# A change to a kernel

A Trainium2 kernel in raw Bass. Each change is traced through the code before it is run; then its result is given, and at the end why.

## The inputs

From the reference program:

~~~python
D_MODEL = 2048
BATCH = 1
SEQ = 512
DEPTH = 1
DEC_BATCH = 8
DEC_SEQ = 4
PAST_LEN = 4096
PAGE_SIZE = 128
MIX_A = D_MODEL // 2
MIX_B = D_MODEL - MIX_A
GDN_HEADS = 8
GDN_DK = MIX_A // GDN_HEADS
GDN_DV = MIX_A // GDN_HEADS
QK_W = GDN_HEADS * GDN_DK
QKV_W = 2 * QK_W + GDN_HEADS * GDN_DV
CONV_W = 4
CHUNK = 64
POOL_WINDOWS = (2, 4, 8, 16)
POOL_GROUPS = len(POOL_WINDOWS)
POOL_CH = MIX_B // POOL_GROUPS
POOL_BUF = max(POOL_WINDOWS) - 1
N_MEM = 256
X_HEADS = 4
X_HEAD_DIM = D_MODEL // X_HEADS
EPS = 1e-6
COL_ZA = QKV_W
COL_A = COL_ZA + GDN_HEADS * GDN_DV
COL_B = COL_A + GDN_HEADS
COL_U = COL_B + GDN_HEADS
COL_ZB = COL_U + MIX_B
IN_COLS = COL_ZB + MIX_B
kernel_name = "hymba_gdn_pool_memxattn_step"
_drawn_inputs = setup_inputs
def setup_inputs(seed: int = 0) -> dict:
    key = jax.random.key(seed)
    ks = jax.random.split(key, 26)
    f32 = jnp.float32
    n_l = DEPTH
    def nrm(k, shape, scale):
        return jax.random.normal(k, shape, f32) * scale
    def gain(k, shape):
        return 1.0 + 0.02 * jax.random.normal(k, shape, f32)
    dt = jnp.exp(jax.random.uniform(ks[11], (n_l, GDN_HEADS), f32, math.log(1e-3), math.log(1e-1)))
    dt_bias = dt + jnp.log(-jnp.expm1(-dt))
    a_log = jnp.log(jax.random.uniform(ks[12], (n_l, GDN_HEADS), f32, 1.0, 16.0))
    return {
        "x_prompt": nrm(ks[0], (BATCH, SEQ, D_MODEL), 1.0),
        "x_sample": nrm(ks[1], (DEC_BATCH, DEC_SEQ, D_MODEL), 1.0),
        "mem_prompt": nrm(ks[2], (BATCH, N_MEM, D_MODEL), 1.0),
        "cache_mem_k": nrm(ks[3], (n_l, DEC_BATCH, N_MEM, X_HEADS, X_HEAD_DIM), 1.0),
        "cache_mem_v": nrm(ks[4], (n_l, DEC_BATCH, N_MEM, X_HEADS, X_HEAD_DIM), 1.0),
        "state_delta": nrm(ks[5], (n_l, DEC_BATCH, GDN_HEADS, GDN_DK, GDN_DV), 0.1),
        "state_conv": nrm(ks[6], (n_l, DEC_BATCH, CONV_W - 1, QKV_W), 1.0),
        "state_pool": nrm(ks[7], (n_l, DEC_BATCH, POOL_BUF, MIX_B), 1.0),
        "norm_mix": gain(ks[8], (n_l, D_MODEL)),
        "w_in": nrm(ks[9], (n_l, D_MODEL, IN_COLS), D_MODEL ** -0.5),
        "conv_w": nrm(ks[10], (n_l, CONV_W, QKV_W), CONV_W ** -0.5),
        "a_log": a_log,
        "dt_bias": dt_bias,
        "gdn_norm": gain(ks[13], (n_l, GDN_DV)),
        "pool_w": nrm(ks[14], (n_l, POOL_GROUPS, POOL_CH, POOL_CH), POOL_CH ** -0.5),
        "pool_scale": gain(ks[15], (n_l, MIX_B)),
        "w_out": nrm(ks[16], (n_l, D_MODEL, D_MODEL), D_MODEL ** -0.5),
        "norm_mem": gain(ks[17], (n_l, D_MODEL)),
        "norm_cross": gain(ks[18], (n_l, D_MODEL)),
        "w_cq": nrm(ks[19], (n_l, D_MODEL, D_MODEL), D_MODEL ** -0.5),
        "w_ck": nrm(ks[20], (n_l, D_MODEL, D_MODEL), D_MODEL ** -0.5),
        "w_cv": nrm(ks[21], (n_l, D_MODEL, D_MODEL), D_MODEL ** -0.5),
        "w_co": nrm(ks[22], (n_l, D_MODEL, D_MODEL), D_MODEL ** -0.5),
        "norm_final": gain(ks[23], (D_MODEL,)),
    }
def setup_inputs(seed=0):
    import zlib
    import numpy as np
    out = dict(_drawn_inputs(seed))
    spreads = {}
    factors = {'gdn_norm': 7.543,
     'pool_scale': 8.0,
     'norm_mem': 2.824,
     'norm_cross': 8.0,
     'norm_final': 2.868}
    for name, (base, spread) in spreads.items():
        noise = np.random.default_rng([zlib.crc32(name.encode()), seed]).standard_normal(out[name].shape)
        drawn = base * np.exp(spread * noise) if base else spread * noise
        out[name] = jnp.asarray(drawn.astype(out[name].dtype))
    for name, factor in factors.items():
        out[name] = (out[name] * factor).astype(out[name].dtype)
    return out
~~~

## The kernel

This version passes the check below. Parts that the changes do not touch are left out, as marked.

~~~python
from contextlib import ExitStack
import numpy as np
import concourse.bass as bass
from concourse import mybir
F32 = mybir.dt.float32
F32R = mybir.dt.float32r
ALU = mybir.AluOpType
ACT = mybir.ActivationFunctionType
AX_X = mybir.AxisListType.X
P = 128
D = 2048
KT = D // P
# ... lines 13 to 15 left out
TOK = SEQ + NS
HALF = TOK // 2
HEADS = 8
# ... lines 19 to 60 left out
def constants():
# ... lines 62 to 76 left out
    for g, w in enumerate(WINDOWS):
        c[:, C_INV + 16 * g:C_INV + 16 * g + 16] = 1.0 / np.minimum(w, np.arange(16) + 1)
    c[:, C_EPS] = EPS
    c[:, C_LNQ] = -0.5 * np.log(P)
    c[:, C_REQ:] = (np.arange(NS)[None, :] // NT == np.arange(NB)[:, None]).reshape(1, NB * NS)
    return c
class Reused:
    def __init__(self, sem, left_at):
        self.sem, self.left_at = sem, left_at
    def at(self, v):
        return v + self.left_at
class Tiles:
    def __init__(self, wait, run):
        self.wait, self.run = wait, run
def build(nc, t):
    with ExitStack() as ctx:
        ARENA, ARENA_END = 16512, 229344
        def sem(name):
            return ctx.enter_context(nc.semaphore(name))
        def put(name, shape, dtype, at):
            return nc.alloc_sbuf_tensor_at(name, [P] + list(shape), dtype, offset=ARENA + 4 * at)
        def area(start, end):
            pos = [start]
            def take(name, shape, dtype=F32):
                n = int(np.prod(shape))
                o = put(name, shape, dtype, pos[0])
                pos[0] += -(-n // 8) * 8
                assert pos[0] <= end, (name, pos[0], end)
                return o
            take.pos = pos
            return take
        M_RAW = 0
        M_HIGH = M_RAW + 4 * D
        M_A = M_HIGH + 2 * D
        M_B = M_A + 2 * KT * TOK
        M_C = M_B + KT * TOK
        M_END = (ARENA_END - ARENA) // 32 * 8
        raw = [put(f"w_raw{i}", [KT, P], F32, M_RAW + i * D) for i in range(4)]
        low = [put(f"w_low{i}", [KT, P], F32R, M_RAW + i * D) for i in range(4)]
        high = [put(f"w_high{i}", [KT, P], F32R, M_HIGH + i * D) for i in range(2)]
        raw_wide = [put(f"w_raw_wide{i}", [KW, 512], F32, M_RAW + i * D) for i in range(4)]
        low_wide = [put(f"w_low_wide{i}", [KW, 512], F32R, M_RAW + i * D) for i in range(4)]
        high_wide = [put(f"w_high_wide{i}", [KW, 512], F32R, M_HIGH + i * D) for i in range(2)]
        a_hi = put("a_hi", [KT, TOK], F32R, M_A)
        a_lo = put("a_lo", [KT, TOK], F32R, M_A + KT * TOK)
        keep = area(M_C, M_END)
        cst = keep("cst", [NCONST])
        gain = keep("gain", [NGAIN])
        convw = keep("convw", [4, 3, HEADS])
        cols = keep("cols", [4, 5, HEADS])
        stat = keep("stat", [16])
        M_W = keep.pos[0]
        M_HIMIX = M_END - KT * TOK
        M_DELTA = M_W + 3400
        M_ROWS = M_END - 576
        ident = cst[:, C_ID:C_ID + P]
        ones = cst[:, C_ONE:C_ONE + P]
        eps_col = cst[:, C_EPS:C_EPS + 1]
        pj = ctx.enter_context(nc.psum_tensor("pj", [P, 4, 512], F32))
        dk = ctx.enter_context(nc.psum_tensor("dk", [P, 4, 512], F32))
        xT_d = nc.dram_tensor("xT_scratch", [KT, P, TOK], F32, kind="Internal").ap()
        x2T_d = nc.dram_tensor("x2T_scratch", [KT, P, TOK], F32, kind="Internal").ap()
        kT_d = nc.dram_tensor("kT_scratch", [KT, P, MEM], F32, kind="Internal").ap()
        row_d = nc.dram_tensor("row_scratch", [2, HEADS, TOK], F32, kind="Internal").ap()
        def at_least(eng, s, v):
            if not (isinstance(v, int) and v <= 0):
                if isinstance(s, Reused):
                    eng.wait_ge(s.sem, s.at(v))
                else:
                    eng.wait_ge(s, v)
        w_loaded = [sem(f"w_loaded{i}") for i in range(4)]
# ... lines 148 to 153 stand in the diff
        COUNT = {"mem": 8, "head": 8, "pool": 4, "out": 4, "cq": 4, "co": 4}
        w_in, w_out, w_cq, w_ck, w_cv, w_co = (t[n].rearrange("o (k p) n -> p (o k) n", p=P)
                                               for n in ("w_in", "w_out", "w_cq", "w_ck", "w_cv", "w_co"))
        def source(stage, j, q, v=False):
            if stage == "mem":
                return (w_cv if v else w_ck)[:, KW * q:KW * q + KW, bass.ds((j - 4 if v else j) * 512, 512)]
            if stage == "head":
                return w_in[:, :, bass.ds(j * P + q * MIX, P)]
            if stage == "pool":
                return w_in[:, :, bass.ds(j * 256 + (COL_ZB if q < 2 else COL_U) + (q % 2) * P, P)]
            return {"out": w_out, "cq": w_cq, "co": w_co}[stage][:, :, bass.ds(j * 512 + q * P, P)]
        def load_ahead(sp, stage, j, q, v=False):
            n = FIRST[stage] + j
            if q == 0:
                src = source(stage, j, 3, v)
            elif isinstance(j, int) and j + 1 == COUNT[stage]:
                if stage == "co":
                    return
                src = source(STAGES[STAGES.index(stage) + 1], 0, q - 1)
            else:
                src = source(stage, j + 1, q - 1, v or (isinstance(j, int) and j == 3))
            at_least(sp, tile_done, 4 * n + q)
            wide = stage == "mem" and not (j + 1 == COUNT[stage] and q > 0)
            dst = (raw_wide if wide else raw)[(q + 3) % 4]
            sp.dma_start(dst[:], src).then_inc(w_loaded[(q + 3) % 4], 16)
        def is_mem(n):
            return isinstance(n, int) and n < FIRST["head"]
        def cast_high(act, stage, j, q):
            n = FIRST[stage] + j + q // 4
            q = q % 4
# ... lines 184 to 190 stand in the diff
            n = FIRST[stage] + j + q // 4
            q = q % 4
            if isinstance(n, int) and 4 * n >= NTILE:
                return
            dve.wait_ge(hi_cast, 4 * n + q + 1)
            lo, w, hi = (low_wide, raw_wide, high_wide) if is_mem(n) else (low, raw, high)
            dve.tensor_tensor(lo[q][:], w[q][:], hi[q % 2][:].bitcast(F32), ALU.subtract).then_inc(lo_split, 1)
# ... lines 198 to 219 stand in the diff
            return pj[:, 2 * (q % 2):2 * (q % 2) + 2, 0:HALF] if n_tok == TOK else pj[:, 2 * (q % 2), 0:n_tok]
        def halves(x):
            return x.rearrange("p (b n) -> p b n", b=2)
        hm_hi = put("hm_hi", [KT, MEM], F32R, M_B)
        hm_lo = put("hm_lo", [KT, MEM], F32R, M_B + KT * MEM)
        vrow = put("vrow", [2, P], F32, M_A)
        scrow = put("scrow", [QKV], F32, M_W)
        sct = put("sct", [3, HEADS, NB, 3], F32, M_END - 3 * HEADS * NB * 3)
        take = area(M_W, M_END - 576)
        xin = [take(f"xin{i}", [D]) for i in range(2)]
        xst = take("xst", [D])
        xsm = put("xsm", [D], F32, M_A + KT * TOK)
        xts = take("xts", [KT, P])
        kts = take("kts", [4, MEM])
        mst = take("mst", [2, 512])
        const_loaded, vec_loaded, vec_turned, vec_ready = (sem(n) for n in (
            "const_loaded", "vec_loaded", "vec_turned", "vec_ready"))
        x_loaded, squared, rooted, inverted, x_scaled = (sem(n) for n in (
            "x_loaded", "squared", "rooted", "inverted", "x_scaled"))
        x_turned = sem("x_turned")
        x_high = sem("x_high")
        x_bank = sem("x_bank")
        xts_stored, kts_stored, m_turned, kts_ready, mst_stored = (sem(n) for n in (
            "xts_stored", "kts_stored", "m_turned", "kts_ready", "mst_stored"))
        mem1_loaded = sem("mem1_loaded")
        MEM_GROUPS, KEY_GROUPS = 8, 4
        def banks_before(n):
            return 0 if n == 0 else 8 * (n - 1)
        def x_stats(act, n, src, rows):
            if n == 1:
                act.wait_ge(mem1_loaded, 16)
            else:
                act.wait_ge(x_loaded, 16 * max(n, 1))
            xs, o = (xsm, 4) if n == 1 else (xst, 0)
            if n != 1:
                at_least(act, x_turned, banks_before(n))
            act.activation(xs[0:rows, :], src[0:rows, :], ACT.Square,
                           accum_out=stat[0:rows, o:o + 1]).then_inc(squared, 1)
            act.wait_ge(squared, n + 1)
            if n == 0:
                act.wait_ge(const_loaded, 16)
            act.activation(stat[0:rows, o + 1:o + 2], stat[0:rows, o:o + 1], ACT.Sqrt, scale=1.0 / D,
                           bias=eps_col[0:rows, :]).then_inc(rooted, 1)
        def x_scale(dve, n, src, rows):
            xs, o = (xsm, 4) if isinstance(n, int) and n == 1 else (xst, 0)
            dve.wait_ge(rooted, n + 1)
            dve.reciprocal(stat[0:rows, o + 2:o + 3], stat[0:rows, o + 1:o + 2]).then_inc(inverted, 1)
            dve.wait_ge(inverted, n + 1)
            dve.tensor_scalar(xs[0:rows, :], src[0:rows, :], stat[0:rows, o + 2:o + 3], None, ALU.mult).then_inc(x_scaled, 1)
        def x_turn(pe, src, c, slot, part, rows):
            at_least(pe, x_bank, c - 1)
            for m in range(4):
                k = 4 * part + m
                mm = pe.transpose(dk[:, slot % 3, m * rows:(m + 1) * rows], src[0:rows, k * P:(k + 1) * P],
                                  ident[0:rows, 0:rows])
            mm.then_inc(x_turned, 1)
        def x_take_high(act, c, slot, part, dst, lo, rows, g0):
            act.wait_ge(x_turned, c + 1)
            for m in range(4):
                k = 4 * part + m
                a = act.activation(dst[:, k, bass.ds(lo, rows)], dk[:, slot % 3, m * rows:(m + 1) * rows], ACT.Copy,
                                   scale=gain[:, g0 + k:g0 + k + 1])
            a.then_inc(x_high, 1)
        def x_take_low(dve, nhigh, slot, part, hi, dst, lo, rows, g0):
            dve.wait_ge(x_high, nhigh + 1)
            for m in range(4):
                k = 4 * part + m
                a = dve.scalar_tensor_tensor(dst[:, k, bass.ds(lo, rows)], dk[:, slot % 3, m * rows:(m + 1) * rows],
# ... lines 288 to 334 left out
        def multiply_mem(pe, j, q, steps):
            w = 4 * j + q
            pe.wait_ge(hi_cast, w + 1)
# ... lines 338 to 340 left out
            for wt, xs in ((high_wide[q % 2], (hm_hi, hm_lo)), (low_wide[q], (hm_hi,))):
                if len(xs) == 1:
                    pe.wait_ge(lo_split, w + 1)
                for k in range(KW):
                    for x in xs:
                        for m in range(2):
                            mm = pe.matmul(pj[:, 2 * (j % 2) + m, :], x[:, KW * q + k, m * P:(m + 1) * P], wt[:, k, :],
                                           start=(q == 0 and u == 0), stop=(q == 3 and u == 11))
                        if u == 11:
                            mm.then_inc(tile_done, 1)
                        for step in steps.get(u, ()):
                            step(pe)
                        u += 1
        def pe_mem(pe):
# ... lines 355 to 391 left out
            for j in range(MEM_GROUPS):
                for q in range(4):
                    steps = {}
                    if j == 0:
                        pe.wait_ge(x_bank, 2 * q + 2)
                        if q < 3:
                            steps = {2: [turn_mem(2 * q + 2)], 7: [turn_mem(2 * q + 3)]}
                    if 1 <= j <= 5:
                        steps = {3: [turn(j, 2 * q)], 9: [turn(j, 2 * q + 1)]}
                    if 1 <= j <= KEY_GROUPS and 1 <= q <= 2:
                        steps[6] = [turn_keys(j - 1, q - 1)]
                    if j == 7 and q == 0:
                        steps[6] = [turn_conv]
                    multiply_mem(pe, j, q, steps)
        def take_natural(eng, g, m):
            eng.wait_ge(tile_done, 4 * g + 4)
# ... lines 408 to 410 left out
            o, i = mst[:, m, :], pj[:, 2 * (g % 2) + m, :]
# ... lines 412 to 523 left out
        mixo = put("mixo", [KT, TOK], F32, M_B)
# ... lines 525 to 565 left out
        ab_raw = take("ab_raw", [KT, 16])
        ab_f = take("ab_f", [KT, 64])
        ab_hi = take("ab_hi", [KT, 64], F32R)
        ab_lo = take("ab_lo", [KT, 64], F32R)
# ... lines 570 to 598 left out
        def pe_rows(pe):
            pe.wait_ge(ab_low, 1)
            pe.wait_ge(vec_ready, 2)
            for k in range(KT):
                for m, (wt, x) in enumerate(((ab_hi, a_hi), (ab_hi, a_lo), (ab_lo, a_hi))):
                    for b in range(2):
                        mm = pe.matmul(dk[0:64, b, 0:HALF], wt[:, k, :], x[:, k, b * HALF:(b + 1) * HALF],
                                       start=(k == 0 and m == 0), stop=(k == KT - 1 and m == 2))
# ... lines 607 to 681 left out
        def pe_cols(pe):
            pe.wait_ge(row_ready, 1)
            for i, r in enumerate((r_g, r_beta, r_egl, r_nb)):
# ... lines 685 to 692 left out
        def pool_ext(pool, h, q):
            if isinstance(h, int) and h == 0 and q == 0:
# ... lines 695 to 705 left out
        def act_take(act, h, q):
            act.wait_ge(tile_done, 4 * (8 + h) + q + 1)
# ... lines 708 to 713 left out
            act.activation(ext[:, 3:3 + HALF], pj[:, b, 0:HALF], ACT.Copy)
            act.activation(ext[:, 3 + HALF:3 + SEQ], pj[:, b + 1, 0:SEQ - HALF], ACT.Copy)
            act.activation(ext_sample(ext)[:, :, 3:CSEG],
                           pj[:, b + 1, SEQ - HALF:HALF].rearrange("p (b t) -> p b t", b=NB), ACT.Copy).then_inc(pj_read, 1)
        def pe_ext(h, q):
            def step(pe):
                pe.wait_ge(ecol_ready, 3 * h + q + 1)
                pe.transpose(pj[0:3, 2 * (q % 2), 0:P], ext[:, SEQ:SEQ + 3], ident)
                pe.transpose(pj[0:24, 2 * (q % 2), P:2 * P], ecol[:].rearrange("p b j -> p (b j)"), ident).then_inc(ext_turned, 1)
            return step
        def act_st(act, h, q):
            act.wait_ge(ext_turned, 3 * h + q + 1)
            at_least(act, st_stored, 96 * h)
            act.activation(st[0:3, q, 0, :], pj[0:3, 2 * (q % 2), 0:P], ACT.Copy)
            act.activation(st[0:24, q, 1, :], pj[0:24, 2 * (q % 2), P:2 * P], ACT.Copy).then_inc(st_ready, 1)
# ... lines 729 to 980 left out
        def pe_delta(n):
# ... lines 982 to 1121 left out
            return [norms, gram, replicate, turn_v, Tiles(level16_p_wait, level16_p), Tiles(level16_u_wait, level16_u), Tiles(level32_p_wait, level32_p), Tiles(level32_u_wait, level32_u), Tiles(level64_p_wait, level64_p), Tiles(level64_u_wait, level64_u),
# ... lines 1123 to 1131 left out
        def delta_steps(n):
            steps = [{}, {}, {}, {}]
            for (q, k), f in zip(PLACE, pe_delta(n)):
                steps[q].setdefault(k, []).append(f)
            return steps
        def sp_delta(sp, n, q):
            if q == 0:
# ... lines 1139 to 1141 left out
                for i, o in enumerate((gcb, betab)):
# ... lines 1143 to 1157 left out
        def is_first(h):
            return isinstance(h, int) and h == 0
        def sp_heads(sp):
            def body(h):
                for q in range(4):
                    load_ahead(sp, "head", h, q)
# ... lines 1164 to 1176 left out
        def act_heads(act):
            def body(h):
                for q in range(4):
                    def cast():
                        cast_high(act, "head", h, q + 1)
# ... lines 1182 to 1200 left out
        def dve_heads(dve):
            def body(h):
                for q in range(4):
                    def split():
                        split_low(dve, "head", h, q + 1)
# ... lines 1206 to 1242 left out
        def pe_heads(pe):
            def body(h):
                steps = delta_steps(h - 1) if not is_first(h) else [{5: [pe_rows]}, {}, {}, {4: [pe_cols]}]
                for q in range(4):
                    if q > 0:
                        steps[q].setdefault(EXT_AT[q], []).append(pe_ext(h, q - 1))
                    at_least(pe, st_ready, (3 * h, 0, 3 * h + 1, 3 * h + 2)[q])
                    multiply(pe, "head", h, q, tokens(a_hi), tokens(a_lo), TOK, steps[q])
# ... lines 1251 to 1262 left out
        mix_hi = put("mix_hi", [KT, TOK], F32R, M_HIMIX)
        mix_lo = put("mix_lo", [KT, TOK], F32R, M_B)
# ... lines 1265 to 1302 left out
        def act_pool(act):
            def body(g):
                first = is_first(g)
                for q in range(4):
# ... lines 1307 to 1327 left out
                    act.wait_ge(tile_done, w + 1)
# ... lines 1329 to 1335 left out
                    act.activation(ux[:, BUF:BUF + HALF], pj[:, b, 0:HALF], ACT.Copy)
                    act.activation(ux[:, BUF + HALF:BUF + SEQ], pj[:, b + 1, 0:SEQ - HALF], ACT.Copy)
                    act.activation(u_sample(ux)[:, :, BUF:USEG],
                                   pj[:, b + 1, SEQ - HALF:HALF].rearrange("p (b t) -> p b t", b=NB), ACT.Copy)
                    act.activation(u_sample(ux)[:, :, 0:BUF],
                                   pj[:, b, HALF:HALF + NB * BUF].rearrange("p (b j) -> p b j", b=NB), ACT.Copy).then_inc(pj_read, 1)
            for g in range(NG):
                body(g)
        def act_ust(act, g, i):
            act.wait_ge(ux_turned, 2 * g + i + 1)
            at_least(act, ust_stored, 16 * 9 * (2 * g + i))
            act.activation(ust[0:BUF, 0, :], pj[0:BUF, 2 * i, 0:P], ACT.Copy)
            act.activation(ust[0:NS, 1, :], pj[0:NS, 2 * i, P:2 * P], ACT.Copy).then_inc(ust_ready, 1)
        MIX_PARTS = ((0, 4), (4, 8), (8, 14), (14, 16))
        def mix_take_high(act, m):
# ... lines 1351 to 1357 left out
            act.activation(mix_hi[:, a:b, :], mixo[:, a:b, :], ACT.Copy).then_inc(mix_high, 1)
        def mix_take_low(dve, m):
            a, b = MIX_PARTS[m]
            dve.wait_ge(mix_high, m + 1)
            dve.tensor_tensor(mix_lo[:, a:b, :], mixo[:, a:b, :], mix_hi[:, a:b, :].bitcast(F32), ALU.subtract).then_inc(mix_low, 1)
# ... lines 1363 to 1425 left out
        def pe_ux(g, i):
            def step(pe):
                pe.wait_ge(ucol_ready, 2 * g + i + 1)
                pe.transpose(pj[0:BUF, 2 * i, 0:P], ux[:, SEQ:SEQ + BUF], ident)
                pe.transpose(pj[0:NS, 2 * i, P:2 * P], ucol[:], ident).then_inc(ux_turned, 1)
# ... lines 1431 to 1444 left out
        def pe_pool(pe):
            def body(g):
                first = is_first(g)
                steps = delta_steps(HEADS - 1) if first else [{}, {}, {}, {}]
                if not first:
                    steps[0][9] = [pe_ux(g - 1, 1)]
                    steps[1][4] = [pe_map(g - 1)]
                steps[3].setdefault(2, []).append(pe_ux(g, 0))
                for q in range(4):
# ... lines 1454 to 1458 left out
                    if q >= 2:
                        pe.wait_ge(spool_loaded, 16 * g + 16)
                        pe.wait_ge(pj_read, w - 1)
                        pe.transpose(pj[:, 2 * (q % 2), HALF:HALF + NB * BUF], spool[0:NB * BUF, (q - 2) * P:(q - 1) * P],
                                     ident[0:NB * BUF, 0:NB * BUF]).then_inc(spool_turned, 1)
                    multiply(pe, "pool", g, q, tokens(a_hi), tokens(a_lo), TOK, steps[q])
# ... lines 1465 to 1474 left out
        (h_high, h_low, sqx_ready, acc_zero, acc_done) = (sem(n) for n in (
            "h_high", "h_low", "sqx_ready", "acc_zero", "acc_done"))
        def sp_residual(sp, stage, j, q):
            src = xT_d if stage == "out" else x2T_d
            r = (0 if stage == "out" else 16) + 4 * j + q
            if not (isinstance(r, int) and r < 2):
                sp.wait_ge(pj_read, 4 * FIRST[stage] + 4 * j + q - 1)
# ... lines 1482 to 1499 left out
            body(1)
            body(2)
            body(3)
        def sp_x2(sp, j, q):
            sp.dma_start(x2T_d[4 * j + q, :, :], x2[q % 2][:]).then_inc(x2_stored[q % 2], 16)
        def act_out(act):
            def body(j):
                for q in range(4):
                    cast_high(act, "out", j, q + 1)
                    if is_first(j) and q == 0:
                        act_ust(act, NG - 1, 1)
                        mix_take_high(act, 3)
                    i = 4 * j + q
                    act.wait_ge(pj_read, 80 + i + 1)
                    act.activation(a_hi[:, bass.ds(i, 1), :].rearrange("p o n -> p (o n)"), x2[q % 2][:], ACT.Copy,
                                   scale=gain[:, bass.ds(G_CROSS + i, 1)]).then_inc(h_high, 1)
                    at_least(act, acc_done, i)
                    act.activation(sqx[:], x2[q % 2][:], ACT.Square).then_inc(sqx_ready, 1)
            body(0)
            with act.Fori(1, 4) as j:
                body(j)
        def dve_out(dve):
            def body(j):
                for q in range(4):
                    if is_first(j) and q == 0:
                        dve_windows(dve, NG - 1, 1)
                    split_low(dve, "out", j, q + 1)
                    if is_first(j) and q == 0:
                        dve_map(dve, NG - 1)
                        mix_take_low(dve, 3)
                    i = 4 * j + q
                    dve.wait_ge(tile_done, 80 + i + 1)
                    dve.wait_ge(xr_loaded[q % 2], 32 * j + 16 * (q // 2) + 16)
                    at_least(dve, x2_stored[q % 2], 32 * j + 16 * (q // 2))
                    at_least(dve, sqx_ready, i - 1)
                    at_least(dve, h_low, i - 1)
                    dve.tensor_tensor(halves(x2[q % 2][:]), product(q), halves(xr[q % 2][:]), ALU.add).then_inc(pj_read, 1)
                    dve.wait_ge(h_high, i + 1)
                    dve.scalar_tensor_tensor(a_lo[:, bass.ds(i, 1), :].rearrange("p o n -> p (o n)"), x2[q % 2][:],
                                             gain[:, bass.ds(G_CROSS + i, 1)],
                                             a_hi[:, bass.ds(i, 1), :].rearrange("p o n -> p (o n)").bitcast(F32),
                                             ALU.mult, ALU.subtract).then_inc(h_low, 1)
            body(0)
            with dve.Fori(1, 4) as j:
                body(j)
        def pool_sum(pool, r0):
            if r0 == 0:
                pool.wait_ge(pooled, NG)
                pool.memset(acc[:], 0.0).then_inc(acc_zero, 1)
            else:
                pool.wait_ge(sv_done.sem, sv_done.at(8))
                pool.memset(acc[:], 0.0).then_inc(acc_zero, 1)
            pool.wait_ge(acc_zero, 1 if r0 == 0 else 2)
            def body(i):
                pool.wait_ge(sqx_ready, r0 + i + 1)
                at_least(pool, acc_done, r0 + i)
                pool.tensor_tensor(acc[:], acc[:], sqx[:], ALU.add).then_inc(acc_done, 1)
            body(0)
            with pool.Fori(1, 16) as i:
                body(i)
        def pe_out(pe):
            def split(m):
                return lambda pe: pe.wait_ge(mix_low, m)
            pe.wait_ge(ust_ready, 7)
            pe.wait_ge(mix_low, 2)
            for q in range(4):
                steps = {}
                if q == 0:
                    steps = {1: [pe_ux(NG - 1, 1)], 6: [pe_map(NG - 1)], 7: [split(3)], 13: [split(4)]}
                if q == 1:
                    pe.wait_ge(ust_ready, 8)
                multiply(pe, "out", 0, q, tokens(mix_hi), tokens(mix_lo), TOK, steps)
            with pe.Fori(1, 4) as j:
                for q in range(4):
                    multiply(pe, "out", j, q, tokens(mix_hi), tokens(mix_lo))
        qx = put("qx", [KT, TOK], F32, M_B)
        col2 = put("col2", [16], F32, M_END - 64)
        rsb = put("rsb", [NS], F32, M_END - 48)
        own = put("own", [NB, NS], F32, M_END - 64 - NB * NS)
        req = put("req", [NB, NS], F32, M_END - 64 - 2 * NB * NS)
        own_loaded = Reused(vec_loaded, 16 * 8)
        sums_done, col2_root, col2_inv, col2_ready, qs_scaled = (sem(n) for n in (
            "sums_done", "col2_root", "col2_inv", "col2_ready", "qs_scaled"))
        def is_final(j):
            return isinstance(j, int) and j == 3
        def sp_cq(sp):
            def body(j):
                for q in range(4):
                    if is_final(j) and q > 0:
                        sp.wait_ge(tile_done, 4 * FIRST["cq"] + 4 * j + q)
                        load_half(sp, t["cache_mem_k"], (1, 1, 2)[q - 1], (0, 1, 0)[q - 1], KEYS_AT)
                    else:
                        load_ahead(sp, "cq", j, q)
                    if is_first(j) and q > 0:
                        if q == 1:
                            for i in range(2):
                                sp.wait_ge(x2_stored[i], 128)
                            sp.wait_ge(sums_done, 1)
                            sp.wait_ge(kts_stored, 64)
                            sp.wait_ge(mst_stored, 128)
                        if q < 3:
                            load_half(sp, t["cache_mem_k"], 0, q - 1, KEYS_AT)
                        else:
                            sp_ktb(sp, 0)
                            sp_ktb(sp, 1)
                    if is_final(j) and q == 0:
                        sp_vtb(sp, 0)
                        sp_vtb(sp, 1)
                    if is_first(j) and q == 0:
                        sp.wait_ge(pj_read, 96)
                        sp_x2(sp, 3, 3)
                        sp.wait_ge(tile_done, 96)
                        sp.dma_start(own[:], t["consts"][:, C_REQ:C_REQ + NB * NS].rearrange("p (b n) -> p b n", b=NB)).then_inc(
                            own_loaded.sem, 16)
            body(0)
            with sp.Fori(1, 3) as j:
                body(j)
            body(3)
        def act_cq(act):
            def body(j):
                for q in range(4):
                    if not (is_final(j) and q == 3):
                        cast_high(act, "cq", j, q + 1)
                    if is_first(j) and q == 1:
                        act.wait_ge(sums_done, 1)
                        act.activation(col2[:, 0:4], dk[:, 0, 0:4], ACT.Sqrt, scale=1.0 / D, bias=eps_col)
                        act.activation(rsb[:], dk[:, 1, 0:NS], ACT.Sqrt, scale=1.0 / D, bias=eps_col).then_inc(col2_root, 1)
                    act.wait_ge(tile_done, 96 + 4 * j + q + 1)
                    act.activation(halves(qx[:, bass.ds(4 * j + q, 1), :].rearrange("p o n -> p (o n)")), product(q),
                                   ACT.Copy).then_inc(pj_read, 1)
            body(0)
            with act.Fori(1, 3) as j:
                body(j)
            body(3)
        def dve_cq(dve):
            def body(j):
                for q in range(4):
                    if not (is_final(j) and q == 3):
                        split_low(dve, "cq", j, q + 1)
                    if is_first(j) and q == 1:
                        dve.wait_ge(col2_root, 1)
                        dve.reciprocal(col2[:, 0:4], col2[:, 0:4])
                        dve.reciprocal(rsb[:], rsb[:]).then_inc(col2_inv, 1)
                        dve.wait_ge(col2_inv, 1)
                        dve.tensor_scalar(col2[:, 0:4], col2[:, 0:4], XD ** -0.5, None, ALU.mult)
                        dve.tensor_scalar(rsb[:], rsb[:], XD ** -0.5, None, ALU.mult).then_inc(col2_ready, 1)
                        dve.wait_ge(own_loaded.sem, own_loaded.at(16))
                        dve.wait_ge(col2_ready, 1)
                        dve.tensor_tensor(req[:], own[:], rsb[:].unsqueeze(1).to_broadcast([P, NB, NS]),
                                          ALU.mult).then_inc(qs_scaled, 1)
            body(0)
            with dve.Fori(1, 3) as j:
                body(j)
            body(3)
            for i in range(2):
                dve.wait_ge(x2_stored[i], 128)
            dve.wait_ge(pj_read, 112)
            dve.wait_ge(qs_scaled, 1)
        def token_sums(pe, first):
            pe.wait_ge(acc_done, 16 if first else 32)
            for i in range(4):
                pe.matmul(dk[:, 0, i:i + 1], acc[:, i * P:(i + 1) * P], ones[:, 0:1], start=True, stop=True)
            if first:
                pe.matmul(dk[:, 1, 0:NS], ones, acc[:, SEQ:TOK], start=True, stop=True).then_inc(sums_done, 1)
            else:
                pe.matmul(dk[S_, 0, 4:5], acc[:, SEQ:TOK], ones[:, 0:1], start=True, stop=True).then_inc(sums_done, 1)
        def pe_cq(pe):
            pe.wait_ge(h_low, 15)
            multiply(pe, "cq", 0, 0, tokens(a_hi), tokens(a_lo), TOK,
                     {14: [lambda pe: pe.wait_ge(h_low, 16)], 15: [lambda pe: token_sums(pe, True)]})
            for q in range(1, 4):
                multiply(pe, "cq", 0, q, tokens(a_hi), tokens(a_lo))
            with pe.Fori(1, 4) as j:
                for q in range(4):
                    multiply(pe, "cq", j, q, tokens(a_hi), tokens(a_lo))
        take = area(M_W, M_END - 64 - 2 * NB * NS)
        prb = take("prb", [4, MEM])
        ptb = take("ptb", [2, SEQ])
        prt = take("prt", [2, XH, NS])
        prs = take("prs", [MEM])
        m8 = take("m8", [16])
        M_MASKED = take.pos[0]
        qmb = [take(f"qmb{i}", [KT, NS]) for i in range(2)]
        pmb = [put(f"pmb{i}", [2, XH, NS], F32, M_MASKED + i * 2 * XH * NS) for i in range(4)]
        svr = take("svr", [XD])
        assert take.pos[0] >= M_W + 6 * TOK
        ktb = [take(f"ktb{i}", [DT, MEM]) for i in range(2)]
        vtb = [take(f"vtb{i}", [2, XD]) for i in range(2)]
        kct = [[put(f"kct{i}_{h}", [DT, MEM], F32, M_A + i * KT * TOK + h * DT * MEM) for h in range(XH)] for i in range(2)]
        SLOTS = ("w", "raw_a", "raw_b", "high", "hi_end", "lo_end")
        kv = {"w": take("kv_w", [2, D]), "raw_a": put("kv_raw_a", [2, D], F32, M_RAW),
              "raw_b": put("kv_raw_b", [2, D], F32, M_RAW + 2 * D), "high": put("kv_high", [2, D], F32, M_HIGH),
              "hi_end": put("kv_hi_end", [2, D], F32, M_A + 8 * TOK),
              "lo_end": put("kv_lo_end", [2, D], F32, M_A + KT * TOK + 8 * TOK)}
        kv_loaded = {name: sem(f"kv_{name}_loaded") for name in SLOTS}
        KEYS_AT = (("w", 1), ("raw_a", 1), ("raw_b", 1), ("high", 1), ("hi_end", 1), ("lo_end", 1), ("w", 2), ("raw_b", 2))
        VALUES_AT = (("raw_a", 2), ("high", 2), ("hi_end", 2), ("lo_end", 2), ("w", 3), ("raw_b", 3), ("high", 3), ("w", 4))
        def load_half(sp, cache_of, b, m, places):
            slot, _ = places[b]
            sp.dma_start(kv[slot][:, m, :], cache_of[0, b, m * P:(m + 1) * P, :, :].rearrange("p h d -> p (h d)")).then_inc(
                kv_loaded[slot], 16)
        def loaded(pe, b, places):
            slot, use = places[b]
            pe.wait_ge(kv_loaded[slot], 32 * use)
        m4 = put("m4", [16], F32, M_END - 16)
        ktb_loaded = [sem(f"ktb_loaded{i}") for i in range(2)]
        vtb_loaded = [sem(f"vtb_loaded{i}") for i in range(2)]
        kc_turned = Reused(t0_done, HEADS)
        sk_done = Reused(p1_done, 3 * HEADS)
        svr_turned = Reused(kk_done, HEADS)
        prs_turned = Reused(v_turned, HEADS)
        sv_done = Reused(tu_done, 3 * HEADS)
        sc_done = Reused(ks_done, 3 * HEADS)
        p_turned = Reused(vn_done, 4 * HEADS)
        cx_done = Reused(so_done, 4 * HEADS)
        kct_a = Reused(p1_ready, 3 * HEADS)
        svr_a = Reused(sq_done, HEADS)
        qm_ready = Reused(lt_ready, HEADS)
        pm_ready = Reused(masked, HEADS)
        exp_s = Reused(ln_done, HEADS)
        prt_ready = Reused(rn_done, HEADS)
        sv_high = Reused(d_exp, HEADS)
        exp_p = Reused(eg_ready, HEADS)
        ptb_a = Reused(oln_done, HEADS)
        cx_high = Reused(rno_ready, HEADS)
        kct_v = Reused(u_next, 3 * HEADS)
        nmax_s = Reused(d_ready, HEADS)
        prs_ready = Reused(kq_normed, HEADS)
        ctx_low_s = Reused(qg_ready, HEADS)
        mx_done = Reused(at_ready, HEADS)
        nmax = Reused(u_ready, HEADS)
        prb_ready = Reused(kd_ready, HEADS)
        ptb_v = Reused(vb_ready, HEADS)
        cx_low = Reused(r_ready, 3 * HEADS)
        rcp_p = Reused(vn_ready, 4 * HEADS)
        rcp_s = Reused(hc_ready, HEADS)
        mm_s = Reused(comp_ready, HEADS)
        def sp_attention(sp):
            keys, values = t["cache_mem_k"], t["cache_mem_v"]
            def load(cache_of, b, places):
                for m in range(2):
                    load_half(sp, cache_of, b, m, places)
            sp.wait_ge(tile_done, 112)
# ... lines 1743 to 1771 left out
        def turned_at(u):
            return (dk[:, 0:2, :], dk[:, 2:4, :], pj[:, 2:4, :])[u % 3]
        def pe_sample_keys(pe):
# ... lines 1775 to 1784 left out
            def scores(b):
# ... lines 1786 to 1788 left out
                for d in range(DT):
                    for h in range(XH):
                        mm = pe.matmul(pj[h * NS:(h + 1) * NS, 0, 0:MEM], qmb[b % 2][:, DT * h + d, :], kct[b % 2][h][:, d, :],
# ... lines 1792 to 1805 left out
        def queries(dve, b):
            at_least(dve, sk_done, b - 1)
            dve.tensor_tensor(qmb[b % 2][:], qx[:, :, SEQ:TOK], req[:, b:b + 1, :].to_broadcast([P, KT, NS]),
# ... lines 1809 to 1825 left out
        def pe_attention(pe):
# ... lines 1827 to 1846 left out
            def context(h, ds):
# ... lines 1848 to 1851 left out
                for d in ds:
                    at_least(pe, cx_low, 4 * h + d - 1)
                    for m in range(2):
                        mm = pe.matmul(pj[:, 2 + d % 2, :], vtb[h % 2][:, m, d * P:(d + 1) * P], ptb[:, m, :], start=(m == 0), stop=(m == 1))
                    mm.then_inc(cx_done.sem, 1)
            def values(b):
                pe.wait_ge(pm_ready.sem, pm_ready.at(b + 1))
                loaded(pe, b, VALUES_AT)
                for m in range(2):
                    for h in range(XH):
                        mm = pe.matmul(pj[h * NS:(h + 1) * NS, 0, :], pmb[b % 4][:, m, h, :],
# ... lines 1863 to 1869 left out
            for m in range(2):
                mm = pe.transpose(pj[:, 1, m * P:(m + 1) * P], prs[:, m * P:(m + 1) * P], ident)
# ... lines 1872 to 1891 left out
            for d in range(DT):
                mm = pe.transpose(pj[:, 1, d * P:(d + 1) * P], svr[:, d * P:(d + 1) * P], ident)
# ... lines 1894 to 1897 left out
        svt = pj[:, 1, :].rearrange("p (d h n) -> p d h n", d=DT, h=XH)
        def act_attention(act):
            act.wait_ge(tile_done, 112)
# ... lines 1901 to 1903 left out
            act.activation(prs[:], pj[:, 0, 0:MEM], ACT.Exp, bias=m8[:, 1:2], accum_out=m8[:, 2:3]).then_inc(exp_s.sem, 1)
# ... lines 1905 to 1913 left out
            act.activation(prt[:].rearrange("p m h n -> p (m h n)"), pj[:, 1, 0:MEM], ACT.Copy).then_inc(prt_ready.sem, 1)
            for h in range(XH):
# ... lines 1916 to 1920 left out
                else:
                    act.wait_ge(sv_done.sem, sv_done.at(8))
                    act.activation(svr[:], pj[:, 0, :], ACT.Copy).then_inc(svr_a.sem, 1)
                    cast_high(act, "co", 0, 0)
                for d in range(DT):
# ... lines 1926 to 1929 left out
                    act.activation(a_hi[:, DT * h + d, 0:SEQ], pj[:, 2 + d % 2, :], ACT.Copy).then_inc(cx_high.sem, 1)
        def dve_attention(dve):
            dve.wait_ge(tile_done, 112)
# ... lines 1933 to 1936 left out
            dve.tensor_reduce(m8[:, 0:1], pj[:, 0, 0:MEM], AX_X, ALU.max).then_inc(mm_s.sem, 1)
# ... lines 1938 to 1956 left out
            for h in range(XH):
# ... lines 1958 to 1971 left out
                for d in range(DT):
# ... lines 1973 to 1978 left out
                    dve.tensor_tensor(a_lo[:, DT * h + d, 0:SEQ], pj[:, 2 + d % 2, :], a_hi[:, DT * h + d, 0:SEQ].bitcast(F32),
                                      ALU.subtract).then_inc(cx_low.sem, 1)
        xg = put("xg", [KT, TOK], F32, M_B)
# ... lines 1982 to 2014 left out
        def act_co(act):
# ... lines 2016 to 2032 left out
            for n in range(5):
                rows = P if n < 4 else NS
                for c in (0, 2):
                    act.wait_ge(y_turned.sem, y_turned.at(4 * n + c + 1))
                    at_least(act, y_stored[n % 2], 16 * (n // 2))
                    act.activation(yb[n % 2][0:rows, c * 512:(c + 1) * 512], pj[0:rows, c, :], ACT.Copy,
                                   scale=rs3[0:rows, n:n + 1]).then_inc(y_act, 1)
        def dve_co(dve):
            def body(j):
                for q in range(4):
                    split_low(dve, "co", j, q + 1)
                    i = 4 * j + q
                    dve.wait_ge(tile_done, 112 + i + 1)
# ... lines 2046 to 2057 left out
            for n in range(5):
                rows = P if n < 4 else NS
                for c in (1, 3):
                    dve.wait_ge(y_turned.sem, y_turned.at(4 * n + c + 1))
                    at_least(dve, y_stored[n % 2], 16 * (n // 2))
                    dve.tensor_scalar(yb[n % 2][0:rows, c * 512:(c + 1) * 512], pj[0:rows, c, :], rs3[0:rows, n:n + 1], None,
                                      ALU.mult).then_inc(y_dve.sem, 1)
        def pe_co(pe):
            pe.wait_ge(ctx_low_s.sem, ctx_low_s.at(1))
            pe.wait_ge(cx_low.sem, cx_low.at(16))
            with pe.Fori(0, 4) as j:
                for q in range(4):
                    multiply(pe, "co", j, q, tokens(a_hi), tokens(a_lo))
            pe.wait_ge(xg_ready, 16)
            pe.wait_ge(pj_read, 128)
            for n in range(5):
                rows = P if n < 4 else NS
                if n == 1:
                    token_sums(pe, False)
                for c in range(4):
# ... lines 2078 to 2082 left out
                    for m in range(4):
                        mm = pe.transpose(pj[0:rows, c, m * P:(m + 1) * P], xg[:, 4 * c + m, n * P:n * P + rows], ident)
# ... lines 2085 to 2135 left out
def kernel(**inputs):
# ... lines 2137 to 2146 left out
    for i, (name, shape) in enumerate(OUTPUTS):
# ... lines 2148 to 2151 left out
~~~

## The check

Each version is built for the chip and then run in the instruction-level simulator with its race detector on. The run must end, and the outputs must be finite and agree with the reference within bounds. A version can fail by a data race, a semaphore race, a deadlock, NaN or inf, wrong values, a read of memory that it has not written, or a refusal by the build. The simulator fills memory that was never written with NaN and refuses most reads of bytes that still belong to an earlier tile.

## Change 1, to the kernel above

~~~diff
--- before.py
+++ after.py
@@ -148,6 +148,7 @@
         hi_cast = sem("hi_cast")
         lo_split = sem("lo_split")
         tile_done = sem("tile_done")
+        high_used = sem("high_used")
         pj_read = sem("pj_read")
         STAGES = ("mem", "head", "pool", "out", "cq", "co")
         FIRST = {"mem": 0, "head": 8, "pool": 16, "out": 20, "cq": 24, "co": 28}
@@ -184,7 +185,10 @@
             if isinstance(n, int) and 4 * n >= NTILE:
                 return
             act.wait_ge(w_loaded[q], 16 * n + 16)
-            at_least(act, tile_done, 4 * n + q - 1)
+            if is_mem(n) or (isinstance(n, int) and 4 * n + q < 4 * FIRST["head"] + 2):
+                at_least(act, tile_done, 4 * n + q - 1)
+            else:
+                at_least(act, high_used, 4 * n + q - 1 - 4 * FIRST["head"])
             hi, w = (high_wide, raw_wide) if is_mem(n) else (high, raw)
             act.activation(hi[q % 2][:], w[q][:], ACT.Copy).then_inc(hi_cast, 1)
         def split_low(dve, stage, j, q):
@@ -198,22 +202,27 @@
         def multiply(pe, stage, j, q, xh, xl, n_tok=TOK, steps=None):
             w = 4 * (FIRST[stage] + j) + q
             steps = steps or {}
-            pe.wait_ge(lo_split, w + 1)
+            pe.wait_ge(hi_cast, w + 1)
             at_least(pe, pj_read, 4 * FIRST["head"] - 4 if is_first(j) and stage == "head" and q == 0 else w - 1)
             parts = [(0, HALF), (HALF, HALF)] if n_tok == TOK else [(0, n_tok)]
-            for k in range(KT):
-                for m, (wt, x) in enumerate(((high[q % 2], xh), (high[q % 2], xl), (low[q], xh))):
-                    for b, (o, n) in enumerate(parts):
-                        if m == 2 and b == len(parts) - 1:
-                            for step in steps.get(k, ()):
-                                if isinstance(step, Tiles):
-                                    step.wait(pe)
-                        mm = pe.matmul(pj[:, 2 * (q % 2) + b, 0:n], wt[:, k, :], x(k, o, n),
-                                       start=(k == 0 and m == 0), stop=(k == KT - 1 and m == 2))
-                if k == KT - 1:
+            order = [(high[q % 2], x, k) for k in range(KT) for x in (xh, xl)] + [(low[q], xh, k) for k in range(KT)]
+            for u, (wt, x, k) in enumerate(order):
+                if u == 2 * KT:
+                    pe.wait_ge(lo_split, w + 1)
+                for b, (o, n) in enumerate(parts):
+                    if u % 3 == 2 and b == len(parts) - 1:
+                        for step in steps.get(u // 3, ()):
+                            if isinstance(step, Tiles):
+                                step.wait(pe)
+                    mm = pe.matmul(pj[:, 2 * (q % 2) + b, 0:n], wt[:, k, :], x(k, o, n),
+                                   start=(u == 0), stop=(u == 3 * KT - 1))
+                if u == 2 * KT - 1:
+                    mm.then_inc(high_used, 1)
+                if u == 3 * KT - 1:
                     mm.then_inc(tile_done, 1)
-                for step in steps.get(k, ()):
-                    (step.run if isinstance(step, Tiles) else step)(pe)
+                if u % 3 == 2:
+                    for step in steps.get(u // 3, ()):
+                        (step.run if isinstance(step, Tiles) else step)(pe)
         def tokens(x):
             return lambda k, o, n: x[:, k, o:o + n]
         def product(q, n_tok=TOK):
~~~

### Trace

1. Hunks in order.
 (a) A new semaphore `high_used`.
 (b) `cast_high`: for mem tiles and tiles 32 and 33 the wait stays `tile_done >= w-1`. For all others it becomes `high_used >= w-1-32`, where w = 4n+q. The buffers are `high[0..1]`.
 (c) `multiply` waits on `hi_cast` in place of `lo_split`. The loop over k with three products each becomes one list of 48 entries: 32 high products (k = 0..15, xh then xl), then 16 low products. `lo_split` is waited on at u = 32, `high_used` is raised at u = 31 and `tile_done` at u = 47. Step k is now called after u = 3k+2. The PSUM banks `pj[:, 2*(q%2)+b]` are unchanged.

2. Semaphore arithmetic of `high_used`. `multiply` first runs at w = 32 (head, j = 0, q = 0) and adds one per tile, so after tile w the value is w-31. A cast for w overwrites the buffer of tile w-2, which needs the value w-33, and the code asks for `4*n+q-1-32` = w-33. At w = 34 this is 1 (tile 32). At w = 80 it is 47 (tile 78). At w = 112 it is 79 (tile 110). Tiles 32 and 33 wait for `tile_done` 31 and 32, covering the mem tiles 30 and 31, which never raise `high_used`. A symbolic h starts at 2, so w >= 41 there and the new branch is the right one. The counts agree.

3. Does `tile_done` order anything else for the cast? `split_low` on the Vector engine reads `hi[q % 2]` for tile w, and the cast of w+2 overwrites it. `high_used` is raised at u = 31, before `pe.wait_ge(lo_split, w + 1)` at u = 32, so by itself it says nothing of the Vector read. Other waits of the Scalar queue may supply the order. In `act_cq`, `act.wait_ge(tile_done, 96 + 4 * j + q + 1)` stands before the next cast. In `act_out`, `act.wait_ge(pj_read, 80 + i + 1)` follows a Vector add that waited for tile i. Tile completion contains `lo_split`, so these two are ordered. For head q = 0..2, `act_take` has such a wait, but its place relative to `cast()` and the q = 3 case are in lines left out. This stays open and is not counted.

4. Raw and low slots: `split_low` writes `low[q]` over `raw[q]`, the low matmuls begin at u = 32 after `lo_split >= w+1`, and `load_ahead` still waits on `tile_done`. The loads are safe.

5. PSUM accumulation. `start=(u == 0)` applies to both halves b = 0 and 1, each in its own bank, and `stop` falls on u = 47. The skill's PSUM page has the first matmul clear the bits and the later ones add, and each bank sees one start. Operands, shapes and dtypes are the same as before, so nothing becomes illegal. A full tile still makes 48 entries times two halves.

6. Do the steps keep their meaning? The old loop finished all three products of k, then ran `steps[k]`, so a wait in step 7 preceded every read of k = 8. Now entry u = 2k reads xh at k and u = 2k+1 reads xl at k, while step k runs after u = 3k+2. A step that guards later k slices therefore has to be checked again. Two places put such waits in steps: `pe_out` and `pe_cq`.

7. `pe_out`, q = 0, w = 80. Before the call: `pe.wait_ge(mix_low, 2)`. MIX_PARTS is (0,4), (4,8), (8,14), (14,16), and `mix_take_low(m)` raises `mix_low` to m+1, so 2 covers k = 0..7. The steps are `{1: [pe_ux...], 6: [pe_map(NG - 1)], 7: [split(3)], 13: [split(4)]}`. By hand:
 - u = 0..15: k = 0..7, covered.
 - u = 5: step 1. u = 20: step 6, `pe_map(3)`.
 - u = 16, 17: `mix_hi[:, 8]` and `mix_lo[:, 8]` are read. `split(3)` comes after u = 23, by which time k = 8..11 have been read.
 - u = 28..31: k = 14 and 15 are read. `split(4)` comes after u = 41.

8. Could part 3 (k = 14, 15) already be ordered by something else? Its writers are `mix_take_high(act, 3)` and `mix_take_low(dve, 3)`. On the Vector queue the latter follows `dve_map(dve, NG - 1)` in `dve_out` body 0. That handles the last pool group, whose map is issued on the tensor queue at u = 20. Between u = 20 and u = 31 the printed tensor stream has just one wait, `split(3)`, for `mix_low >= 3`, which does not include the fourth part. The next, `lo_split >= 81` at u = 32, is after the reads; that tile's split also precedes the `out` body. The copies into `mix_hi[:, 14:16]` and the subtraction into `mix_lo[:, 14:16]` are hence unordered with the matmul reads. Other engines run on their own streams and synchronise only through semaphores, as the skill's architecture page says. `mix_lo` is placed at `M_B`, as is `mixo`, so the moving operand may be the unsplit mix or older bytes.

9. Could some pool-stage wait save k = 8..13? It may well be that `mix_low` is 3 by then, as the hidden lines might show, but step 8 does not depend on it.

10. `pe_cq`, tile 96: `pe.wait_ge(h_low, 15)`, then `{14: [wait h_low 16], 15: [token_sums]}`. `h_low` of 15 covers slices 0..14. Slice 15 is read at u = 30 and 31, while step 14 runs after u = 44. The writers are the Scalar cast into `a_hi[:, 15]`, then the Vector operation into `a_lo[:, 15]` that raises `h_low` to 16. Before u = 30 the other waits are `hi_cast >= 97` and `pj_read >= 95`. The cast for w = 96 is issued in `act_out` at j = 3, q = 3, ahead of the Scalar copy of slice 15, and `pj_read` 95 is the add of i = 14. Neither reaches the writes of slice 15. This is a second race of the same form.

11. Deadlock check in `pe_out`: `split(4)` at u = 41 needs the map (u = 20), the Scalar cast of tile 81 (needs `high_used >= 48`, raised by tile 79) and the Vector split of tile 81 (needs `hi_cast` 82). None of these needs tile 80 to finish, so the kernel keeps moving. The start of head tile 32 without `lo_split` 33 is covered, since the mem tiles of groups 6 and 7 waited on later Vector increments than the x turns, which end at j = 5.

12. Weighing. The certain fault is that matmuls in the first `out` tile read k = 14, 15 of `mix_hi`/`mix_lo` ahead of the wait on `mix_low` 4, with `pe_cq` repeating it at slice 15. The open `split_low` question would, if real, also be a race. Wrong values or NaN could follow from the stale slices, but the unordered accesses should be reported by the race detector first. Forecast: a data race.

Verdict before the run: it fails with a data race (chance of passing: 3 in 100).

### Result

The version read memory that it had not written, or went out of bounds.

~~~text
RuntimeError: Attempt to read data for sbuf tensor mix_hi_150 (id: 107) accessed memory that's uninitialized
~~~

## Trying a fix

Steps 7 and 8 found it: `mix_hi_150` is the `mix_hi` that tile 80 reads before `split(4)`; the message names no slice. The repair tried here puts each wait before its slices' high products, keeping `pe_map` ahead of `split(4)`. Step 10's wait moves likewise.

~~~diff
--- before.py
+++ after.py
@@ -1575,5 +1575,5 @@
                 steps = {}
                 if q == 0:
-                    steps = {1: [pe_ux(NG - 1, 1)], 6: [pe_map(NG - 1)], 7: [split(3)], 13: [split(4)]}
+                    steps = {1: [pe_ux(NG - 1, 1)], 4: [split(3)], 6: [pe_map(NG - 1)], 8: [split(4)]}
                 if q == 1:
                     pe.wait_ge(ust_ready, 8)
@@ -1676,5 +1676,5 @@
             pe.wait_ge(h_low, 15)
             multiply(pe, "cq", 0, 0, tokens(a_hi), tokens(a_lo), TOK,
-                     {14: [lambda pe: pe.wait_ge(h_low, 16)], 15: [lambda pe: token_sums(pe, True)]})
+                     {9: [lambda pe: pe.wait_ge(h_low, 16)], 15: [lambda pe: token_sums(pe, True)]})
             for q in range(1, 4):
                 multiply(pe, "cq", 0, q, tokens(a_hi), tokens(a_lo))
~~~

Step 4 runs after u = 14, before slice 8 at u = 16; step 8 after u = 26, before slice 14 at u = 28; step 9 after u = 29, before slice 15 at u = 30. The map at u = 20 still precedes `split(4)`, and no moved wait needs its own tile to finish, so a deadlock is unlikely. The remaining risk is the `split_low` order that step 3 left open. Chance of passing: 80 in 100.

The patched version passed the check.

The patched version passed, which bears out that a wait on `mix_low` came too late for slices read in tile 80. Both waits moved together, so the run does not tell which of them let the reported read through. Moving the waits cures the fault and keeps the change's order of products. `split(4)` now stands after u = 26 instead of u = 41. `split(3)` now stands ahead of the map at u = 20; that the third part does not need that map rests on lines left out, and the run that ended bears it out. The `pe_cq` hunk was not tested alone, and the patched version was not run on a chip.

## Why change 1 failed

The rule that decides the case comes from the code: a wait placed in `steps[k]` protects a slice only if that slice is read after step k. In the passing kernel, `for k in range(KT)` issued all three products of k before step k, so each wait preceded its slices. The architecture page says engines synchronise only through semaphores, so a chip could multiply stale bytes too (not run).

The trace in hindsight. The mechanism in steps 6 to 8 is right, and its counts hold. The forecast went wrong in step 12: "the unordered accesses should be reported by the race detector first". Nothing supported that ranking. Step 8 considered old contents only for `mix_lo`, "placed at `M_B`, as is `mixo`", and did not follow the operand read first. For each k, `xh`, which is `mix_hi`, precedes `xl`. `mix_hi` is placed at its own offset, `M_HIMIX`, and filled part by part. A read before that write can meet unwritten bytes, a failure the check lists. Other tensors are placed over the same arena, so the printed lines alone do not show whether these bytes had ever been written; the message says that the simulator held the bytes read through `mix_hi` to be uninitialized.

Step 10's second fault is real in the failing version, though no run reported it. The patched version does not have it, since the wait for `h_low` 16 now runs after u = 29.

The question that step 3 left open was not settled by the printed lines; the patched version passed without a wait added for it. Step 11's closing remark on head tile 32 rests on Vector queue order that it did not show.

To carry over. When a loop's products are reordered, recompute for each wait hung on a step index which slices are read before it. If the early slice belongs to a tensor being written for the first time, expect an unwritten read as well as a race.
